# Two modulated layers of state-space, retention and latent-attention mixing with gated feed-forward

A Trainium2 kernel in raw Bass, and a series of changes to it. Each change is traced through the code, then its result is given.

Five engine programs run side by side, each with its own loop over `DEPTH` = 2 layers, and counting semaphores whose targets step by a fixed amount per layer order them. SP loads weight blocks into `stage`, ACT makes their high part, DVE or Pool the low part, and PE multiplies into the eight PSUM banks of `ps`. The middle of a layer goes through six steps `q = 2 * c + g`; at the last one ACT copies the three chunks of keys and values from banks 5, 6 and 7 into `kvt`, Pool scales the values into `vtr`, and PE's four state jobs multiply the two into banks 5 and 6. `kvt` lies on the memory of `xt`, chunk for chunk, and `vtr` on that of `stm`, so waits such as `y_ps` and `scaled` also guard the reuse of memory. For two norms per layer Pool adds up squares that ACT writes, and PE sums Pool's total and the newest square over the partitions into bank 7.

## The inputs

The reference program's inputs, by name, type and shape:

~~~text
x_prompt: float32 [1, 128, 1024]
x_sample: float32 [1, 256, 1024]
c: float32 [1, 1024]
state_ssd: float32 [1, 2, 2, 8, 64, 64]
state_ret: float32 [1, 2, 2, 4, 64, 64]
cache_mla_ckv: float32 [1, 2, 128, 128]
cache_mla_krope: float32 [1, 2, 128, 32]
c_ctx: float32 [1024]
w_ada: float32 [2, 1024, 6144]
b_ada: float32 [2, 6144]
norm1_w: float32 [2, 1024]
w_in: float32 [2, 1024, 2736]
ssd_conv_w: float32 [2, 5, 768]
ssd_conv_b: float32 [2, 768]
ssd_dt_bias: float32 [2, 2, 8]
ssd_A_log: float32 [2, 2, 8]
ssd_D: float32 [2, 8]
ssd_norm_w: float32 [2, 512]
ret_decay_logit: float32 [2, 2, 4]
ret_gn_w: float32 [2, 256]
mla_q_norm_w: float32 [2, 256]
mla_w_uq: float32 [2, 256, 384]
mla_kv_norm_w: float32 [2, 128]
mla_w_ukv: float32 [2, 128, 512]
w_out: float32 [2, 1024, 1024]
norm2_w: float32 [2, 1024]
ffn_w1: float32 [2, 1024, 5632]
ffn_w2: float32 [2, 2816, 1024]
final_norm_w: float32 [1024]
~~~

## The kernel

This version passes the check below. Parts that the changes do not touch are left out, as marked.

~~~python
from contextlib import ExitStack
import numpy as np
import concourse.bass as bass
from concourse import mybir
F32 = mybir.dt.float32
F32R = mybir.dt.float32r
BF16 = mybir.dt.bfloat16
ALU = mybir.AluOpType
ACT = mybir.ActivationFunctionType
AX_X = mybir.AxisListType.X
P = 128
D = 1024
KD = D // P
DEPTH = 2
CTX, LAT = 128, 256
T = CTX + LAT
NCH = T // P
EPS = 1e-6
HS, HSG, NS = 8, 4, 64
HR, HM = 4, 4
RANKQ, RANKKV, ROPE, NOPE = 256, 128, 32, 64
DFF = 2816
KF = DFF // P
KH2 = KF // 2
SCALE = float(NOPE + ROPE) ** -0.5
CONVW = 5
PADT = T + 8
CONVT = T + 4
CS = (0, 132, 260)
LATC = CS[1]
BLK = KD * 2 * P
# ... lines 32 to 34 left out
NB = N_WIN + N_WOUT + N_F1 + N_F2
PART_TILES = 8
TURNS = 5
CW = 32
ADA_BESIDE = {1: (0, 1), 2: (2, 3), 3: (4, 5), 4: (6, 7)}
def ada_order():
    turns = [(0, 1)]
    for layer in range(DEPTH):
        first = 6 * layer
        turns += [(first + 2,), (first + 3, first + 4)] + [(p,) for p in range(first + 5, min(first + 8, 6 * DEPTH))]
    return [(p, k) for turn in turns for k in range(KD) for p in turn]
assert DEPTH == 2
def columns(*widths):
    return np.concatenate([[0], np.cumsum(widths)]).tolist()
(C_N1, C_N2, C_CW, C_CB, C_SN, C_GN, C_QN, C_KN, C_DSK, C_DTB, C_ALOG, C_LGB, C_LGC, C_H0S, C_H0R, C_CKV, C_KR,
 C_UQ, C_UKV, SMALLW) = columns(KD, KD, CONVW * 6, 6, 4, 2, 2, 1, 4, 16, 16, 8, 4, 512, 256, P, P, 768, 512)
(K_ID, K_U, K_L, K_SU, K_SL, K_BD, K_ONE, K_PF, K_PB, K_IP, K_IB, K_COS, K_SIN, K_PERM, K_PC, K_EPS, K_BADA, K_FN,
 K_COND, K_SEL, CONSTW) = columns(*[P] * 11, LAT, LAT, NOPE + ROPE, 2, 1, DEPTH * 48, KD, 2 * KD, HS)
U_RQ, U_RK, U_RV, U_MQ, U_CKV, U_KR, U_Z, U_G = 0, 2, 4, 6, 8, 9, 10, 14
KR0 = NOPE
CUMR = (0, 64, 96)
DVE_STEPS = 74
RSTD = 6
SUMS = KD - 2
ATT = [(c, h) for c in range(NCH) for h in range(HM)]
NATT = len(ATT)
def program(nc, x_d, const_d, small_d, win_d, wdt_d, wout_d, wf1_d, wf2_d, wada_d, y_d, sssd_d, sret_d, ckv_d, kr_d):
    with ExitStack() as ctx:
        def sb(name, shape, dt=F32, stack=ctx):
            return stack.enter_context(nc.sbuf_tensor(name, shape, dt))
        def sem(name):
            return ctx.enter_context(nc.semaphore(name))
        stage_in0 = sem("stage_in0")
        stage_in1 = sem("stage_in1")
        ada_in0 = sem("ada_in0")
        ada_in1 = sem("ada_in1")
# ... lines 71 to 87 left out
        hs_decayed = sem("hs_decayed")
        h0_copied = sem("h0_copied")
        cumt_ps = sem("cumt_ps")
        cumt_hi = sem("cumt_hi")
        cumt_rest = sem("cumt_rest")
        cumt_ready = sem("cumt_ready")
        cc_ready = sem("cc_ready")
        scaled = sem("scaled")
        amat_ready = sem("amat_ready")
        sel_ready = sem("sel_ready")
        fact2 = sem("fact2")
        sq_ready = sem("sq_ready")
        sq_summed = sem("sq_summed")
        gsq_ready = sem("gsq_ready")
        ms_ready = sem("ms_ready")
        ln_ready = sem("ln_ready")
        y0_ready = sem("y0_ready")
        rstd_ready = sem("rstd_ready")
        xn_ready = sem("xn_ready")
        h_whole = sem("h_whole")
        h_hi_ready = sem("h_hi_ready")
        h_ready = sem("h_ready")
        u_ready = sem("u_ready")
        conv_ready = sem("conv_ready")
        v_ready = sem("v_ready")
# ... lines 113 to 199 left out
        ps = ctx.enter_context(nc.psum_tensor("ps", [P, 8, 512], F32))
# ... lines 201 to 257 left out
        def cc(k, n=P):
            return const[:, k:k + n]
        def sc(k, n=1):
            return small[:, k:k + n]
        def spread(ap, n, shape):
            return ap.unsqueeze(len(shape)).to_broadcast([P, *shape[1:], n])
        def over(ap, n):
            return ap.unsqueeze(1).to_broadcast([ap.shape[0], n, ap.shape[1]])
# ... lines 266 to 269 left out
        STATE_JOBS = ((0, 0), (0, 1), (1, 0), (2, 1))
        def beside_ffn(L, j):
            i = nc.s_assert_within(j + L * 2 + (N_F1 // 2 - 4), 1, N_F1 // 2 - 2,
                                   skip_runtime_bounds_check_because="the last layer does one iteration")
            p = nc.s_assert_within(j + L * 6 + 5, 5, 6 * DEPTH - 1,
                                   skip_runtime_bounds_check_because="the last layer does one iteration")
            return i, p, j + L * TURNS + 3
        block = ctx.enter_context(nc.Block())
        @block.sync
        def _(sp):
            def load_ada(p, k, w=1):
                for half in range(w):
                    b = k * w + half
                    sp.wait_ge(ada_used, p * KD + b + 1)
                    sp.dma_start(adas[:, b % 4, :], wada_d[p * KD + b]).then_inc(ada_in[b % 4], 16)
            def load_w(L, n, j, dst, src):
                sp.wait_ge(w_split, L * NB + n + 1)
                sp.dma_start(dst, src).then_inc(stage_in[j], 16)
            sp.dma_start(const[:], const_d).then_inc(const_in, 16)
            sp.dma_start(x[:], x_d).then_inc(x_in, 16)
            with sp.Fori(0, DEPTH) as L:
                load_w(L, 0, 0, stage[:, 0, 0:P], wdt_d[L])
                load_w(L, 1, 1, stage[:, 1, :], win_d[L * (N_WIN - 1)])
                sp.wait_ge(rstd_ready, L * RSTD + 1)
                sp.dma_start(small[:], small_d[L]).then_inc(small_in, 16)
                for n in range(2, N_WIN):
                    load_w(L, n, n % 2, stage[:, n % 2, :], win_d[L * (N_WIN - 1) + (n - 1)])
                    for k in ADA_BESIDE.get(n - 1, ()):
                        load_ada(L * 6 + 2, k)
                    if n == 8:
                        sp.wait_ge(ssd_state, L * 3 + 1)
                        sp.dma_start(sssd_d[L], sout[:].rearrange("p a b -> p (a b)")).then_inc(stored, 16)
                for i in range(2):
                    load_w(L, N_WIN + i, i, stage[:, i, :], wout_d[L * N_WOUT + i])
                for k in range(KD):
                    load_ada(L * 6 + 3, k, 2)
                sp.wait_ge(ret_state, L * 4 + 2)
                sp.dma_start(sret_d[L], rout[:].rearrange("p a b c -> p (a b c)")).then_inc(stored, 16)
                sp.wait_ge(ck_ready, L * 3 + 3)
                sp.dma_start(ckv_d[L], ck[:, 0:CTX]).then_inc(stored, 16)
                sp.dma_start(kr_d[L], u[KR0:KR0 + ROPE, U_KR, 0:CTX]).then_inc(stored, 16)
                for i in range(2, N_WOUT):
                    load_w(L, N_WIN + i, i % 2, stage[:, i % 2, :], wout_d[L * N_WOUT + i])
                for j in range(2):
                    load_w(L, j + N_WIN + N_WOUT, j, stage[:, j, :], wf1_d[L * N_F1 + j])
                def load_up(i):
                    for j in range(2):
                        load_w(L, i * 2 + (j + N_WIN + N_WOUT), j, stage[:, j, :], wf1_d[L * N_F1 + i * 2 + j])
                with sp.Fori(1, L * 2 + (N_F1 // 2 - 4)) as i:
                    load_up(i)
                with sp.Fori(0, 3 - L * 2) as t:
                    i, p, turn = beside_ffn(L, t)
                    load_up(i)
                    sp.wait_ge(rstd_ready, L * RSTD + 7)
                    for k in range(KD):
                        load_ada(p, k)
                load_up(N_F1 // 2 - 1)
                with sp.Fori(0, N_F2 // 2) as i:
                    for j in range(2):
                        load_w(L, i * 2 + (j + N_WIN + N_WOUT + N_F1), j, stage[:, j, 0:F2BLK],
                               wf2_d[L * N_F2 + i * 2 + j])
            for k in range(0, KD, 2):
                sp.wait_ge(y_ready, k + 2)
                sp.dma_start(y_d[:, k:k + 2, :], sq[:, k:k + 2, :]).then_inc(stored, 16)
            sp.wait_ge(stored, 16 * (4 * DEPTH + KD // 2))
        @block.tensor
        def _(pe):
            mm, tp = nc.tensor.matmul, nc.tensor.transpose
            def split_mm(out, lhs, rhs, k, n):
                (ah, al), (bh, bl) = lhs, rhs
                mm(out, ah, bh, start=(k == 0), stop=False)
                mm(out, ah, bl, start=False, stop=False)
                return mm(out, al, bh, start=False, stop=(k == n - 1))
            def wtile(j, t):
                return whi[:, j, t * P:(t + 1) * P], wlo[:, j, t * P:(t + 1) * P]
            def hk(k, a=0, b=T):
                return h_hi[:, k, a:b], h_lo[:, k, a:b]
            def w_ready(L, n):
                pe.wait_ge(w_split, L * NB + n + 3)
            def wide_block(L, n, j):
                w_ready(L, n)
                for s in range(2):
                    for k in range(KD):
                        last = split_mm(ps[:, 2 * j + s, 0:T], wtile(j, 2 * k + s), hk(k), k, KD)
                last.then_inc(w_used, 1)
            def ada_block(p, k, w=1, first=False):
                for half in range(w):
                    b = k * w + half
                    src = adaf[:, b // 4, b % 4] if first and b < 12 else adas[:, b % 4]
                    if not first:
                        pe.wait_ge(ada_in[b % 4], p * 32 + 16 * (b // 4) - 32)
                    elif b % 4 == 0:
                        pe.wait_ge(ada_in[b // 4], 16)
                    for j in range(4):
                        last = mm(ps[j * CW:(j + 1) * CW, 4, half * 256:half * 256 + 256], cond[:, k, :],
                                  src[:, j * 256:(j + 1) * 256], start=(b == 0), stop=(b == w * KD - 1))
                    last.then_inc(ada_used, 1)
            def ada_turn(turn, w=1, bank=4):
                pe.wait_ge(ada_out, turn + 1)
                for i in range(2 * w):
                    last = tp(ps[:, bank, i * P:(i + 1) * P], adac[:, i * P:(i + 1) * P], ident)
                last.then_inc(ada_tr, 1)
            def add_square(first, k):
                pe.wait_ge(sq_ready, first + (k + 1))
                return mm(ps[:, 7, 0:T], ones, sq[:, k, :], start=(k == 0), stop=(k == KD - 1))
            def sum_squares(summed, total, squared, newest):
                pe.wait_ge(sq_summed, summed)
                mm(ps[:, 7, 0:T], ones, total, start=True, stop=False)
                pe.wait_ge(sq_ready, squared)
                mm(ps[:, 7, 0:T], ones, newest, start=False, stop=True).then_inc(ms_ready, 1)
            pe.sem_inc(w_used, 2)
            pe.sem_inc(ada_used, 4)
            for k in range(KD):
                last = add_square(0, k)
            last.then_inc(ms_ready, 1)
            pe.wait_ge(cond_ready, 1)
            for k in range(KD):
                ada_block(0, k, 2, True)
            ada_turn(0, 2)
            with pe.Fori(0, DEPTH) as L:
                w_ready(L, 1)
                for k in range(KD):
# ... lines 392 to 434 left out
                def turn_values(c, bank):
                    for t in range(4):
                        last = tp(ps[:, bank, t * P:t * P + P], v[:, t, CS[c]:CS[c] + P], ident)
                    last.then_inc(tr_ps, 1)
# ... lines 439 to 456 left out
                for c in range(NCH):
                    for g in range(2):
# ... lines 459 to 462 left out
                        mm(ps[:, 7, 0:P], v[rows, 4, CS[c]:CS[c] + P], v[rows, 5, CS[c]:CS[c] + P],
                           start=True, stop=True).then_inc(score_ps, 1)
                        if q:
                            pe.wait_ge(seg_ready, L * 6 + q)
# ... lines 467 to 490 left out
                        if c:
                            pe.wait_ge(qsc_ready, L * 4 + q - 1)
                        pe.wait_ge(prob_ready, L * 6 + q + 1)
                        for pair in range(2):
                            heads = (2 * pair, 2 * pair + 1)
                            outs = [ps[o:o + 64, 4, (2 * g + pair) * P:(2 * g + pair) * P + P] for o in (0, 64)]
                            for hh, out in zip(heads, outs):
                                h = g * HSG + hh
                                last = mm(out, xt[:, c, h * 64:h * 64 + 64], ew[:, q % 2, hh, :], start=True, stop=(c == 0))
                            if c:
                                for hh, out in zip(heads, outs):
                                    s0 = (g * HSG + hh) * 64
                                    last = mm(out, enter[c - 1][:, s0:s0 + 64], ec[:, g, hh, :], start=False, stop=True)
                        last.then_inc(y_ps, 1)
                def mean_square(n, tiles):
                    pe.wait_ge(gsq_ready, L * 4 + n)
                    for m, src in enumerate(tiles):
                        last = mm(ps[:, 7, 0:T], ones, src, start=(m == 0), stop=(m == len(tiles) - 1))
                    last.then_inc(ms_ready, 1)
                for s, (c, d) in enumerate(STATE_JOBS):
                    pe.wait_ge(kv_ready, L * 3 + max(c + 1, min(s + 1, 2)))
                    pe.wait_ge(rvt_ready, L * 4 + s + 1)
                    if s >= 2:
                        pe.wait_ge(ret_state, L * 4 + s - 1)
                    for r in range(HR):
                        o = (r % 2) * 64
                        last = mm(ps[o:o + 64, 5 + s % 2, (r // 2) * 64:(r // 2) * 64 + 64],
                                  kvt[:, c, r * 64:r * 64 + 64], vtr[s % 2][:, r * 64:r * 64 + 64], start=True, stop=True)
                    last.then_inc(rst_ps, 1)
                pe.wait_ge(ssd_y, L * 3 + 3)
                ada_block(L * 6 + 3, 0, 2)
                ada_block(L * 6 + 3, 1, 2)
                pe.wait_ge(ret_state, L * 4 + 4)
# ... lines 524 to 554 left out
                perm = const[hrow, K_PERM:K_PERM + NOPE + ROPE]
                mm(ps[hrow, 5, 0:LAT], perm, u[hrow, U_KR, CTX:T], start=True, stop=True).then_inc(krot_ps, 1)
                pe.wait_ge(ry_taken, L + 1)
                for m in range(2):
# ... lines 559 to 573 left out
                for m in range(2):
                    last = mm(ps[:, m, 0:T], cc(K_BD), ry2[:, m, :], start=True, stop=True)
                last.then_inc(ms_ready, 1)
                ada_block(L * 6 + 3, 6, 2)
                pe.wait_ge(kr_ready, L * 3 + 3)
# ... lines 579 to 606 left out
                def wout_tile(half, m, bank):
                    n = N_WIN + 2 * half + m // 4
                    if m % 4 == 0:
                        w_ready(L, n)
                    for k in range(KW2):
                        last = split_mm(ps[:, bank, 0:T], wtile(n % 2, (m % 4) * KW2 + k), hk(half * KW2 + k), k, KW2)
                    last.then_inc(w_used if m % 4 == 3 else wo_ps, 1)
                def keys(c):
                    return (0, 1) if c == 0 else (CTX, 3)
                for i in range(NATT + 3):
                    if i == 2:
                        ada_turn(L * TURNS + 2, 2)
                    if i < NATT:
# ... lines 620 to 623 left out
                        mm(ps[:, i % 2, 0:nk * P], qh[0:96, h, c * P:c * P + P], kh[0:96, h, k0:k0 + nk * P],
                           start=True, stop=True).then_inc(s_ps, 1)
                    if 0 <= i - 2 < NATT:
                        a = i - 2
# ... lines 628 to 645 left out
                        m = i - 3
                        if m == 0:
                            pe.wait_ge(mix_ready, L * KD + KW2)
                            pe.wait_ge(mod_ready, L * TURNS + 4)
                        if m >= 2:
                            pe.wait_ge(x_ready, L * 24 + m)
                        wout_tile(0, m, 4 if m % 2 else 7)
                pe.wait_ge(mix_ready, L * KD + KD)
                for m in range(KD):
                    if m >= 4:
                        pe.wait_ge(x_ready, L * 24 + 6 + m)
                    wout_tile(1, m, m % 4)
                sum_squares(L * 12 + SUMS, sq[:, 0, :], L * 16 + 2 * KD, sq[:, KD - 1, :])
                def ffn_up(i, j):
                    pe.wait_ge(hid_ready, L * N_F1 + i * 2 + (j + 1))
                    wide_block(L, i * 2 + (j + N_WIN + N_WOUT), j)
                pe.wait_ge(hid_ready, L * N_F1 + 1)
                w_ready(L, N_WIN + N_WOUT)
                for k in range(KD):
                    pe.wait_ge(h_ready, L * 16 + KD + k + 1)
                    for s in range(2):
                        last = split_mm(ps[:, s, 0:T], wtile(0, 2 * k + s), hk(k), k, KD)
                last.then_inc(w_used, 1)
                ffn_up(0, 1)
                with pe.Fori(1, L * 2 + (N_F1 // 2 - 4)) as i:
# ... lines 671 to 682 left out
                for j in range(2):
                    ffn_up(N_F1 // 2 - 1, j)
                def ffn_down(i, m, first=False):
                    pe.wait_ge(x_ready, L * 24 + i * 2 + (2 * KD + m))
                    for j in range(2):
                        if first and j:
                            pe.wait_ge(hid_lo_ready, L * KF + KF)
                        w_ready(L, i * 4 + (2 * m + j + N_WIN + N_WOUT + N_F1))
                        for t in range(KH2):
                            k = j * KH2 + t
                            last = split_mm(ps[:, m, 0:T], wtile(j, t), (hid_hi[:, k, :], hid_lo[:, k, :]), k, KF)
                        last.then_inc(w_used, 1)
                pe.wait_ge(hid_lo_ready, L * KF + KH2)
                ffn_down(0, 0, True)
                ffn_down(0, 1)
                with pe.Fori(1, KD // 2) as i:
                    ffn_down(i, 0)
                    ffn_down(i, 1)
                sum_squares(L * 12 + 2 * SUMS, ny[:, 1, :], L * 16 + 3 * KD, nv[:, 1, :])
        @block.scalar
        def _(act):
            f = nc.scalar.activation
            def split_hi(L, n, j, width=BLK):
                act.wait_ge(w_used, L * NB + n + 1)
                act.wait_ge(stage_in[j], in_stage(L, n))
                f(whi[:, j, 0:width], stage[:, j, 0:width], ACT.Copy).then_inc(w_hi, 1)
            def in_stage(L, n):
                if isinstance(n, tuple):
                    i, k = n
                    return L * (16 * NB // 2) + i * 16 + 16 * (k // 2 + 1)
                return L * (16 * NB // 2) + 16 * (n // 2 + 1)
            def split_hi_at(L, i, k, j, width=BLK):
                act.wait_ge(w_used, L * NB + i * 2 + (k + 1))
                act.wait_ge(stage_in[j], in_stage(L, (i, k)))
                f(whi[:, j, 0:width], stage[:, j, 0:width], ACT.Copy).then_inc(w_hi, 1)
            def rstd(val, src, width, inv):
                act.wait_ge(ms_ready, val)
                act.wait_ge(rstd_ready, val)
                y = ny[:, 0:width, :]
                f(y, src, ACT.Ln, bias=eps, scale=inv).then_inc(ln_ready, 1)
                act.wait_ge(ln_ready, val)
                f(y, y, ACT.Exp, scale=-0.5).then_inc(y0_ready, 1)
            def square(k):
                f(sq[:, k, :], x[:, k, :], ACT.Square).then_inc(sq_ready, 1)
            def modulate(L, half):
                a, b = (8, 0) if half == 0 else (32, 24)
                act.wait_ge(fact1 if half == 0 else fact2, L * 2 + 2)
                for k in range(KD):
                    act.wait_ge(xn_ready, L * 16 + (half * KD + k + 1))
# ... lines 732 to 734 left out
                    act.wait_ge(h_whole, L * 32 + half * 16 + 2 * k + 2)
                    f(h_hi[:, k, :], sq[:, k, :], ACT.Copy).then_inc(h_hi_ready, 1)
                    if half == 1 and k == 3:
                        split_hi(L, N_WIN + 5, 1)
# ... lines 739 to 741 left out
            def ffn_tile(L, i, j, width):
                act.wait_ge(w_used, L * NB + i * 2 + (j + N_WIN + N_WOUT + 3))
                act.wait_ge(hid_ready, L * N_F1 + i * 2 + (j + 1))
                f(ny[:, j, :], ps[:, 2 * j, 0:T], ACT.Silu).then_inc(silu_ready, 1)
                split_hi_at(L, i, N_WIN + N_WOUT + j + 2, j, width)
                act.wait_ge(hid_ready, L * N_F1 + i * 2 + (j + 3))
                f(hid_hi[:, bass.ds(i * 2 + j, 1), :], nt[:, j:j + 1, :], ACT.Copy).then_inc(hid_hi_ready, 1)
            def mix_high(L, k, src):
                if k < 6:
                    act.wait_ge(mix_src, L * 6 + k + 1)
                f(h_hi[:, k, :], src, ACT.Copy).then_inc(mix_hi, 1)
            def use_exp_and_ln():
                nc.scalar.preload_act_table_set("natural_log_exp_and_others")
# ... lines 755 to 764 left out
            with act.Fori(0, DEPTH) as L:
# ... lines 766 to 771 left out
                def silu_channels(t):
                    act.wait_ge(conv_ready, L * 6 + t + 1)
                    f(v[:, t, :], v[:, t, :], ACT.Silu, bias=sc(C_CB + t)).then_inc(v_ready, 1)
                def win_out(n):
                    act.wait_ge(w_used, L * NB + n + 3)
                    if n:
                        b = 2 * (n % 2)
                        if n <= 3:
                            f(upad[:, 2 * n - 2:2 * n, 2:2 + CTX], ps[:, b:b + 2, 0:CTX], ACT.Copy)
                            last = f(upad[:, 2 * n - 2:2 * n, LATC + 2:LATC + 2 + LAT], ps[:, b:b + 2, CTX:T], ACT.Copy)
                        elif n == 8:
                            f(u[:, U_CKV, :], ps[:, b, 0:T], ACT.Copy)
                            last = f(u[:, U_KR, :], ps[:, b + 1, 0:T], ACT.Copy)
                        else:
                            last = f(u[:, 2 * n - 8:2 * n - 6, :], ps[:, b:b + 2, 0:T], ACT.Copy)
                        last.then_inc(u_ready, 1)
                    if 0 < n < N_WIN - 1:
                        split_hi(L, n + 2, n % 2)
# ... lines 790 to 819 left out
                for c in range(NCH):
                    for g in range(2):
                        q = 2 * c + g
                        if c:
                            act.wait_ge(row_ps, L * 6 + q + 1)
                            act.wait_ge(y_ps, L * 6 + q)
                            for d in range(2):
                                half = slice(d * 64, d * 64 + 64)
                                f(ec[half, g].rearrange("p h i -> p (h i)"), ps[half, 5 + d, :], ACT.Exp).then_inc(ec_ready, 1)
                        act.wait_ge(seg_ready, L * 6 + q + 1)
                        w = ew[:, q % 2].rearrange("p h i -> p (h i)")
                        f(w, w, ACT.Exp).then_inc(e_ready, 1)
                        if q == 5:
                            for cr in range(NCH - 1):
                                act.wait_ge(kv_ps, L * 3 + cr + 1)
                                f(kvt[:, cr, :], ps[:, 5 + cr, :], ACT.Copy).then_inc(kv_ready, 1)
                        win_out(6 + q)
                        if q == 5:
                            act.wait_ge(y_ps, L * 6 + 6)
                            act.wait_ge(kv_ps, L * 3 + NCH)
                            f(kvt[:, NCH - 1, :], ps[:, 5 + NCH - 1, :], ACT.Copy).then_inc(kv_ready, 1)
                        if q == 0:
                            for d in range(2):
                                for r in range(HR):
                                    f(rmt[d][:, r % 2, r // 2, :], cc((K_PF, K_PB)[d]), ACT.Exp,
                                      scale=lg[:, d * HR + r:d * HR + r + 1])
# ... lines 846 to 878 left out
                for kt in range(4):
                    act.wait_ge(vm_ps, L * 4 + kt + 1)
                    f(vm[:, kt, :], ps[:, 2 if kt % 2 else 7, 0:256], ACT.Copy).then_inc(vm_ready, 1)
                for i in range(NATT + 2):
                    if i < NATT:
# ... lines 884 to 917 left out
                        ffn_tile(L, i, j, BLK)
                for j in range(2):
                    ffn_tile(L, N_F1 // 2 - 1, j, F2BLK)
                def down_split(i, m):
                    for j in range(2):
                        k = 2 * m + j + N_WIN + N_WOUT + N_F1
                        act.wait_ge(w_used, L * NB + i * 4 + (k + 3))
                        act.wait_ge(stage_in[j], L * (16 * NB // 2) + i * 32 + 16 * (k // 2 + 2))
                        f(whi[:, j, 0:F2BLK], stage[:, j, 0:F2BLK], ACT.Copy).then_inc(w_hi, 1)
                def down_square(i, m, first=False):
                    act.wait_ge(x_ready, L * 24 + i * 2 + (m + 2 + 2 * KD))
                    if not first:
                        act.wait_ge(sq_summed, L * 12 + i * 2 + (m + SUMS - 1))
                    f(nv[:, m, :], x[:, bass.ds(i * 2 + m, 1), :].rearrange("p o t -> p (o t)"), ACT.Square)\
                        .then_inc(sq_ready, 1)
                use_exp_and_ln()
                for m in range(2):
                    down_split(0, m)
                    down_square(0, m, True)
                with act.Fori(1, KD // 2 - 1) as i:
                    for m in range(2):
                        down_split(i, m)
                        down_square(i, m)
                down_split(KD // 2 - 1, 0)
                down_square(KD // 2 - 1, 0)
# ... lines 943 to 945 left out
        def _(dve):
            steps = [0]
            tt, ts, stt = nc.vector.tensor_tensor, nc.vector.tensor_scalar, nc.vector.scalar_tensor_tensor
            def step(L, ins):
                steps[0] += 1
                ins.then_inc(dve_step, 1)
                dve.wait_ge(dve_step, (0 if L is None else L * DVE_STEPS) + steps[0])
            def split_lo(L, n, j, width=BLK):
                if isinstance(n, tuple):
                    dve.wait_ge(w_hi, L * NB + n[0] * 2 + (n[1] + 1))
                else:
                    dve.wait_ge(w_hi, L * NB + (n + 1))
                tt(wlo[:, j, 0:width], stage[:, j, 0:width], whi[:, j, 0:width].bitcast(F32), ALU.subtract)\
                    .then_inc(w_split, 1)
            def ada_rows(p, w=1):
                dve.wait_ge(ada_used, p * KD + w * KD + 4)
                nc.vector.tensor_copy(adac[:, 0:w * 256], ps[:, 4, 0:w * 256]).then_inc(ada_out, 1)
            def ada_mod(turn, p, w=1, bank=4):
# ... lines 964 to 971 left out
                last.then_inc(mod_ready, 1)
            def rstd(L, val, src, width, inv):
                n, y, t = nv[:, 0:width, :], ny[:, 0:width, :], nt[:, 0:width, :]
                dve.wait_ge(ln_ready, val)
# ... lines 976 to 978 left out
                step(L, tt(t, t, n, ALU.mult))
                stt(n, t, 1.5, y, ALU.add, ALU.mult).then_inc(rstd_ready, 1)
                dve.wait_ge(rstd_ready, val + 1)
            def normed(L, half):
                def scaled(k):
                    tt(sq[:, k, :], x[:, k, :], nv[:, 0, :], ALU.mult).then_inc(xn_ready, 1)
                a, b = (8, 0) if half == 0 else (32, 24)
                scaled(0)
                scaled(1)
                for k in range(KD):
                    if k % 2 == 0:
                        dve.wait_ge(xn_ready, L * 16 + (half * KD + k + 1))
                        ts(sq[:, k, 0:CTX], sq[:, k, 0:CTX], modl[:, a + k, 0:1], modl[:, b + k, 0:1], ALU.mult,
                           ALU.add).then_inc(h_whole, 1)
                    if k + 2 < KD:
                        scaled(k + 2)
                    if k == KD - 1:
                        dve.wait_ge(w_split, L * NB + (2 if half == 0 else N_WIN + 5) + 3)
                    dve.wait_ge(h_hi_ready, L * 16 + (half * KD + k + 1))
                    tt(h_lo[:, k, :], sq[:, k, :], h_hi[:, k, :].bitcast(F32), ALU.subtract).then_inc(h_ready, 1)
            def mix_low(L, k, src):
                dve.wait_ge(mix_hi, L * KD + k + 1)
                tt(h_lo[:, k, :], src, h_hi[:, k, :].bitcast(F32), ALU.subtract).then_inc(mix_ready, 1)
            def residual(L, bank, m, gate):
                for s, (t0, t1) in enumerate(((0, CTX), (CTX, T))):
                    xm = x[:, m:m + 1, t0:t1] if isinstance(m, int) else x[:, bass.ds(m, 1), t0:t1]
                    gm = modl[:, gate + m, s:s + 1] if isinstance(m, int) else modl[:, bass.ds(m + gate, 1), s]
                    last = stt(xm, ps[:, bank:bank + 1, t0:t1], gm, xm, ALU.mult, ALU.add)
                last.then_inc(x_ready, 1)
            def wout_residual(L, half, m, bank):
                if m % 4 == 3:
                    dve.wait_ge(w_used, L * NB + N_WIN + 2 * half + m // 4 + 3)
                else:
                    dve.wait_ge(wo_ps, L * 12 + half * 6 + m // 4 * 3 + m % 4 + 1)
                residual(L, bank, m, 16)
            def mixer_gates(L):
                dve.wait_ge(mod_ready, L * TURNS + 3)
                nc.vector.tensor_copy(modl[:, 16:24, :], mod[:, base(L, 16), :]).then_inc(gate1_ready, 1)
                dve.wait_ge(gate1_ready, L + 1)
            def base(L, k):
                return bass.ds(L * 48 + k, 8)
# ... lines 1020 to 1031 left out
            with dve.Fori(0, DEPTH) as L:
# ... lines 1033 to 1061 left out
                step(L, tt(spx[:, 0:48].rearrange("p (c n) -> p c n", c=NCH),
                           ps[:, 5, 0:48].rearrange("p (c n) -> p c n", c=NCH), over(sc(C_DTB, 16), NCH), ALU.add))
                stt(spp[:], spx[:], -1.0, spx[:], ALU.mult, ALU.max).then_inc(abs_ready, 1)
                dve.wait_ge(exps_ready, L * 2 + 2)
                step(L, ts(spq[:], sps[:], 2.0, None, ALU.add))
# ... lines 1067 to 1076 left out
                stt(loga.rearrange("p c d h -> p c (d h)"), dts[:, 0:48].rearrange("p (c n) -> p c n", c=NCH), -1.0,
                    over(expa[:], NCH), ALU.mult, ALU.mult).then_inc(loga_ready, 1)
                ts(lg[:], dts[:, 48:60], -1.0, None, ALU.mult).then_inc(loga_ready, 1)
                conv_pair(2)
                conv_pair(4)
# ... lines 1082 to 1105 left out
                for d, half in enumerate(halves):
                    tt(enter[1 - d][half], enter[1 - d][half], ps[half, 7, :], ALU.add).then_inc(ssd_state, 1)
                split_lo(L, 7, 1)
                ada_rows(L * 6 + 2)
# ... lines 1110 to 1188 left out
                for m in range(4):
                    z = u[:, U_Z + m, :]
                    stt(z, z, sc(C_SN + m), nv[:, 0, :], ALU.mult, ALU.mult).then_inc(mix_src, 1)
                ret_probs(1)
                dve.wait_ge(mix_src, L * 6 + 4)
                rstd(L, L * RSTD + 3, ps[:, 7:8, 0:T], 1, 1.0 / RANKQ)
                for m in range(2):
                    q = u[:, U_MQ + m, :]
                    stt(q, q, sc(C_QN + m), nv[:, 0, :], ALU.mult, ALU.mult).then_inc(qn_ready, 1)
                ret_probs(2)
                for m in range(4):
# ... lines 1200 to 1213 left out
                step(L, tt(kr[rrow, 256:512], u[rrow, U_KR, CTX:T], cos, ALU.mult))
                tt(kr[rrow, 256:512], kr[rrow, 256:512], rt[rrow, 0, :], ALU.add).then_inc(kr_ready, 1)
                dve.wait_ge(kr_ready, L * 3 + 3)
                nc.vector.tensor_copy(kh[rrow, :, :], over(kr[rrow, :], HM)).then_inc(kh_rope, 1)
                mixer_gates(L)
                for hp in range(2):
# ... lines 1220 to 1224 left out
                    step(L, tt(q, q, over(cos, 2), ALU.mult))
                    tt(q, q, rt[rrow], ALU.add).then_inc(q_ready, 1)
                dve.wait_ge(ck_ready, L * 3 + 3)
                rstd(L, L * RSTD + 5, ps[:, 0:2, 0:T], 2, 1.0)
                ada_rows(L * 6 + 3, 2)
                for i in range(NATT + 1):
# ... lines 1231 to 1238 left out
                    if i < NATT:
                        nk = 1 if ATT[i][0] == 0 else 3
                        dve.wait_ge(s_ps, L * NATT + i + 1)
                        step(L, nc.vector.reduce_max(att[:, 0, i:i + 1], ps[:, i % 2, 0:nk * P], AX_X))
                        ts(att[:, 1, i:i + 1], att[:, 0, i:i + 1], -SCALE, None, ALU.mult).then_inc(max_ready, 1)
                    if i >= 1:
                        a = i - 1
# ... lines 1246 to 1248 left out
                        w = pr[:, a % 2, 0:nk * P]
                        ts(w, w, att[:, 3, a:a + 1], None, ALU.mult).then_inc(p_ready, 1)
                    if 0 <= i - 4 < KD:
                        wout_residual(L, 0, i - 4, 7 if i % 2 == 0 else 4)
# ... lines 1253 to 1267 left out
                def ffn_tile(i, j, width):
                    dve.wait_ge(silu_ready, L * N_F1 + i * 2 + (j + 1))
                    tt(nt[:, j, :], ny[:, j, :], ps[:, 2 * j + 1, 0:T], ALU.mult).then_inc(hid_ready, 1)
                    split_lo(L, (i, N_WIN + N_WOUT + j + 2), j, width)
                    dve.wait_ge(hid_hi_ready, L * N_F1 + i * 2 + (j + 1))
# ... lines 1273 to 1306 left out
            for k in range(KD):
                stt(sq[:, k, :], x[:, k, :], cc(K_FN + k, 1), nv[:, 0, :], ALU.mult, ALU.mult).then_inc(y_ready, 1)
        @block.gpsimd
        def _(pool):
            g = nc.gpsimd
            dtv = dts[:, 0:48].rearrange("p (c d h) -> p c d h", c=NCH, d=2)
            def split_lo(L, n, j):
                pool.wait_ge(w_split, L * NB + n + 2)
                pool.wait_ge(w_hi, L * NB + n + 1)
                g.tensor_tensor(wlo[:, j, :], stage[:, j, :], whi[:, j, :].bitcast(F32), ALU.subtract)\
                    .then_inc(w_split, 1)
            with pool.Fori(0, DEPTH) as L:
                for n in (1, 2, 4, 5):
                    split_lo(L, n, n % 2)
                g.tensor_copy(late, small[:, C_H0S:C_H0S + 512]).then_inc(h0_copied, 1)
                pool.wait_ge(tedt_ready, L * 2 + 2)
                pool.wait_ge(tr_ready, L * 4 + 4)
                h8 = "p (h n) -> p h n"
                for s, (c, d) in enumerate(STATE_JOBS):
                    g.tensor_tensor(vte[s].rearrange(h8, h=HS), xt[:, c, :].rearrange(h8, h=HS),
                                    spread(tedt[:, d, c, :], 64, [P, HS]), ALU.mult).then_inc(vte_ready, 1)
                pool.wait_ge(st_ps, L * 4 + 4)
                back = nt[:].rearrange("p a t -> p (a t)")[:, 0:HSG * P].rearrange("p (h i) -> p h i", h=HSG)
                for c in range(NCH):
                    for gr in range(2):
                        q = 2 * c + gr
                        pool.wait_ge(stm_ready, L * 12 + 2 * q + 2)
                        if q >= 2:
                            pool.wait_ge(prob_ready, L * 6 + q - 1)
                        if q:
                            pool.wait_ge(amat_ready, L * 6 + q)
                        for d, out in enumerate((amat[:, q % 2], back)):
                            g.tensor_tensor(out, over(stm[:, d, gr, :], HSG),
                                            spread(dtv[:, c, d, gr * HSG:gr * HSG + HSG], P, [P, HSG]), ALU.mult)\
                                .then_inc(scaled, 1)
                        pool.wait_ge(scaled, L * 12 + 2 * q + 2)
                        g.tensor_tensor(amat[:, q % 2], amat[:, q % 2], back, ALU.add).then_inc(amat_ready, 1)
                pool.wait_ge(rmat_ready, L * 2 + 2)
                pool.wait_ge(amat_ready, L * 6 + 6)
                for s, (c, d) in enumerate(STATE_JOBS):
                    pool.wait_ge(kv_ready, L * 3 + c + 1)
                    if s >= 2:
                        pool.wait_ge(rst_ps, L * 4 + s - 1)
                    g.tensor_tensor(vtr[s % 2].rearrange(h8, h=HR), kvt[:, c, 256:512].rearrange(h8, h=HR),
                                    spread(ter[:, d, :], 64, [P, HR]), ALU.mult).then_inc(rvt_ready, 1)
                pool.wait_ge(y_ps, L * 6 + 6)
                for c in range(1, NCH):
                    if c > 1:
                        pool.wait_ge(ry_ps, L * 3 + c)
                    for d in range(2):
                        g.tensor_tensor(qr[:, d], u[:, U_RQ:U_RQ + 2, c * P:c * P + P], rq[d], ALU.mult)\
                            .then_inc(qr_ready, 1)
                for k in range(1, KD - 1):
                    pool.wait_ge(sq_ready, L * 16 + KD + k + 1)
                    if k > 1:
                        pool.wait_ge(sq_summed, L * 12 + k - 1)
                    g.tensor_tensor(sq[:, 0, :], sq[:, 0, :], sq[:, k, :], ALU.add).then_inc(sq_summed, 1)
                split_lo(L, N_WIN + 5, 1)
                for k in range(1, KD - 1):
                    pool.wait_ge(sq_ready, L * 16 + 2 * KD + k + 1)
                    if k > 1:
                        pool.wait_ge(sq_summed, L * 12 + SUMS + k - 1)
                    g.tensor_tensor(ny[:, 1, :], nv[:, 0, :] if k == 1 else ny[:, 1, :], nv[:, k % 2, :], ALU.add)\
                        .then_inc(sq_summed, 1)
def constants(b_ada, final_w, conds):
    a = np.zeros((P, CONSTW), np.float32)
    t = np.arange(P)
    a[:, K_ID:K_ID + P] = np.eye(P)
    a[:, K_U:K_U + P] = t[:, None] <= t
    a[:, K_L:K_L + P] = t[:, None] >= t
    a[:, K_SU:K_SU + P] = t[:, None] < t
    a[:, K_SL:K_SL + P] = t[:, None] > t
    a[:, K_BD:K_BD + P] = (t[:, None] // 64 == t // 64) / 64.0
    a[:, K_ONE:K_ONE + P] = 1.0
    a[:, K_PF:K_PF + P] = np.maximum(t - t[:, None], 0)
    a[:, K_PB:K_PB + P] = np.maximum(t[:, None] - t, 0)
    a[:, K_IP:K_IP + P] = t + 1
    a[:, K_IB:K_IB + P] = P - t
    a[:, K_PC], a[:, K_PC + 1] = P - 1 - t, t
    a[:, K_EPS] = EPS
    half = ROPE // 2
    inv = np.float32(10000.0) ** (-np.arange(0, half, 2, dtype=np.float32) / np.float32(half))
    pos = np.arange(LAT)
    ar = (pos // 64).astype(np.float32)[:, None] * inv
    ac = (pos % 64).astype(np.float32)[:, None] * inv
    ang = np.concatenate([ar, ar, ac, ac], 1).T
    a[KR0:KR0 + ROPE, K_COS:K_COS + LAT] = np.cos(ang)
    a[KR0:KR0 + ROPE, K_SIN:K_SIN + LAT] = np.sin(ang)
    for m in range(ROPE):
        if m % half < half // 2:
            a[KR0 + m + half // 2, K_PERM + KR0 + m] = -1.0
        else:
            a[KR0 + m - half // 2, K_PERM + KR0 + m] = 1.0
    a[:, K_BADA:K_BADA + DEPTH * 48] = b_ada
    a[:, K_FN:K_FN + KD] = final_w
    a[:, K_COND:K_COND + 2 * KD] = conds
    for r in CUMR:
        a[r:r + HS, K_SEL:K_SEL + HS] = np.eye(HS)
    return a
OUTS = [(P, KD, T), (DEPTH, P, 512), (DEPTH, P, 256), (DEPTH, P, CTX), (DEPTH, ROPE, CTX)]
def kernel(x_prompt, x_sample, c, state_ssd, state_ret, cache_mla_ckv, cache_mla_krope, c_ctx, w_ada, b_ada, norm1_w,
# ... lines 1408 to 1414 left out
    def tiles(a):
        a = arr(a)
        return np.moveaxis(a.reshape(*a.shape[:-1], -1, P), -1, -2)
    def blocks(a, width):
        a = arr(a)
        k, m = a.shape[1] // P, a.shape[2] // width
        return a.reshape(n, k, P, m, width).transpose(0, 3, 2, 1, 4).reshape(n, m, P, k * width)
    def everywhere(a):
        a = arr(a).reshape(n, 1, -1)
        return np.broadcast_to(a, (n, P, a.shape[2]))
    def by_rows(a):
        a = np.moveaxis(arr(a).reshape(n, -1, arr(a).shape[-1] // 2, 2), 1, 2)
        a = np.moveaxis(a, 3, 1).reshape(n, 2, -1)
        return np.repeat(a, 64, axis=1)
# ... lines 1429 to 1458 left out
    for name, a in dict(x=xt, const=const, small=small, win=win, wdt=wdt, wout=wout, wf1=wf1, wf2=wf2,
# ... lines 1460 to 1462 left out
        args.append(nc.dram_tensor(f"{name}_dram", a.shape, mybir.dt.from_np(a.dtype), kind="ExternalInput").ap())
    for i, shape in enumerate(OUTS):
        args.append(nc.dram_tensor(f"out_{i}_dram", shape, F32, kind="ExternalOutput").ap())
# ... lines 1466 to 1475 left out
~~~

## The check

Each version is built for the chip and then run in the instruction-level simulator with its race detector on. The run must end, and the outputs must be finite and agree with the reference within bounds. A version can fail by a data race (a PSUM bank conflict among them), a semaphore race, a deadlock, NaN or inf, wrong values, a read of memory that it has not written, or a refusal by the build. The simulator fills memory that was never written with NaN and refuses most reads of bytes that still belong to an earlier tile.

## Change 1, to the kernel above

~~~diff
--- before.py
+++ after.py
@@ -55,7 +55,6 @@
 CUMR = (0, 64, 96)
 DVE_STEPS = 74
 RSTD = 6
-SUMS = KD - 2
 ATT = [(c, h) for c in range(NCH) for h in range(HM)]
 NATT = len(ATT)
 def program(nc, x_d, const_d, small_d, win_d, wdt_d, wout_d, wf1_d, wf2_d, wada_d, y_d, sssd_d, sret_d, ckv_d, kr_d):
@@ -97,7 +96,7 @@
         sel_ready = sem("sel_ready")
         fact2 = sem("fact2")
         sq_ready = sem("sq_ready")
-        sq_summed = sem("sq_summed")
+        sq_used = sem("sq_used")
         gsq_ready = sem("gsq_ready")
         ms_ready = sem("ms_ready")
         ln_ready = sem("ln_ready")
@@ -369,14 +368,9 @@
                 for i in range(2 * w):
                     last = tp(ps[:, bank, i * P:(i + 1) * P], adac[:, i * P:(i + 1) * P], ident)
                 last.then_inc(ada_tr, 1)
-            def add_square(first, k):
+            def add_square(first, k, src=None):
                 pe.wait_ge(sq_ready, first + (k + 1))
-                return mm(ps[:, 7, 0:T], ones, sq[:, k, :], start=(k == 0), stop=(k == KD - 1))
-            def sum_squares(summed, total, squared, newest):
-                pe.wait_ge(sq_summed, summed)
-                mm(ps[:, 7, 0:T], ones, total, start=True, stop=False)
-                pe.wait_ge(sq_ready, squared)
-                mm(ps[:, 7, 0:T], ones, newest, start=False, stop=True).then_inc(ms_ready, 1)
+                return mm(ps[:, 7, 0:T], ones, sq[:, k, :] if src is None else src, start=(k == 0), stop=(k == KD - 1))
             pe.sem_inc(w_used, 2)
             pe.sem_inc(ada_used, 4)
             for k in range(KD):
@@ -508,7 +502,7 @@
                         last = mm(ps[:, 7, 0:T], ones, src, start=(m == 0), stop=(m == len(tiles) - 1))
                     last.then_inc(ms_ready, 1)
                 for s, (c, d) in enumerate(STATE_JOBS):
-                    pe.wait_ge(kv_ready, L * 3 + max(c + 1, min(s + 1, 2)))
+                    pe.wait_ge(kv_ready, L * 3 + c + 1)
                     pe.wait_ge(rvt_ready, L * 4 + s + 1)
                     if s >= 2:
                         pe.wait_ge(ret_state, L * 4 + s - 1)
@@ -655,7 +649,11 @@
                     if m >= 4:
                         pe.wait_ge(x_ready, L * 24 + 6 + m)
                     wout_tile(1, m, m % 4)
-                sum_squares(L * 12 + SUMS, sq[:, 0, :], L * 16 + 2 * KD, sq[:, KD - 1, :])
+                    if m >= 2:
+                        add_square(L * 16 + KD, m - 2)
+                for k in (KD - 2, KD - 1):
+                    last = add_square(L * 16 + KD, k)
+                last.then_inc(ms_ready, 1)
                 def ffn_up(i, j):
                     pe.wait_ge(hid_ready, L * N_F1 + i * 2 + (j + 1))
                     wide_block(L, i * 2 + (j + N_WIN + N_WOUT), j)
@@ -692,13 +690,20 @@
                             k = j * KH2 + t
                             last = split_mm(ps[:, m, 0:T], wtile(j, t), (hid_hi[:, k, :], hid_lo[:, k, :]), k, KF)
                         last.then_inc(w_used, 1)
+                def next_square(k, slot, start=False, stop=False):
+                    pe.wait_ge(sq_ready, L * 16 + k + (2 * KD + 1))
+                    mm(ps[:, 7, 0:T], ones, nv[:, slot, :], start=start, stop=stop)\
+                        .then_inc(ms_ready if stop else sq_used, 1)
                 pe.wait_ge(hid_lo_ready, L * KF + KH2)
                 ffn_down(0, 0, True)
                 ffn_down(0, 1)
+                next_square(0, 0, start=True)
                 with pe.Fori(1, KD // 2) as i:
                     ffn_down(i, 0)
+                    next_square(i * 2 - 1, 1)
                     ffn_down(i, 1)
-                sum_squares(L * 12 + 2 * SUMS, ny[:, 1, :], L * 16 + 3 * KD, nv[:, 1, :])
+                    next_square(i * 2, 0)
+                next_square(KD - 1, 1, stop=True)
         @block.scalar
         def _(act):
             f = nc.scalar.activation
@@ -927,7 +932,7 @@
                 def down_square(i, m, first=False):
                     act.wait_ge(x_ready, L * 24 + i * 2 + (m + 2 + 2 * KD))
                     if not first:
-                        act.wait_ge(sq_summed, L * 12 + i * 2 + (m + SUMS - 1))
+                        act.wait_ge(sq_used, L * (KD - 1) + i * 2 + (m - 1))
                     f(nv[:, m, :], x[:, bass.ds(i * 2 + m, 1), :].rearrange("p o t -> p (o t)"), ACT.Square)\
                         .then_inc(sq_ready, 1)
                 use_exp_and_ln()
@@ -1356,18 +1361,7 @@
                     for d in range(2):
                         g.tensor_tensor(qr[:, d], u[:, U_RQ:U_RQ + 2, c * P:c * P + P], rq[d], ALU.mult)\
                             .then_inc(qr_ready, 1)
-                for k in range(1, KD - 1):
-                    pool.wait_ge(sq_ready, L * 16 + KD + k + 1)
-                    if k > 1:
-                        pool.wait_ge(sq_summed, L * 12 + k - 1)
-                    g.tensor_tensor(sq[:, 0, :], sq[:, 0, :], sq[:, k, :], ALU.add).then_inc(sq_summed, 1)
                 split_lo(L, N_WIN + 5, 1)
-                for k in range(1, KD - 1):
-                    pool.wait_ge(sq_ready, L * 16 + 2 * KD + k + 1)
-                    if k > 1:
-                        pool.wait_ge(sq_summed, L * 12 + SUMS + k - 1)
-                    g.tensor_tensor(ny[:, 1, :], nv[:, 0, :] if k == 1 else ny[:, 1, :], nv[:, k % 2, :], ALU.add)\
-                        .then_inc(sq_summed, 1)
 def constants(b_ada, final_w, conds):
     a = np.zeros((P, CONSTW), np.float32)
     t = np.arange(P)
~~~

The change drops Pool's running sums, has PE accumulate each square in `ps[:, 7]`, with `sq_used` pacing those in `nv`, and makes PE's state jobs wait for `kv_ready` at `L * 3 + c + 1`. Two things are to be checked: whether the `ps[:, 7]` accumulation stays undisturbed from first square to last, and whether ACT has copied a bank into `kvt` before a state job writes that bank.

Of the eight `add_square(L * 16 + KD, ...)` calls only `k = 0` has `start=True`, and PE's matmuls between them, `wout_tile(1, m, m % 4)`, write banks 0 to 3. Between `next_square(0, 0, start=True)` and `next_square(KD - 1, 1, stop=True)` stand, besides the other squares, only `ffn_down` matmuls, in banks 0 and 1. The sums in bank 7 stay whole.

ACT copies bank 5 into `kvt[:, 0, :]`, then bank 6 into `kvt[:, 1, :]`, and raises `kv_ready` once after each. `STATE_JOBS` gives jobs 0 and 1 the same `c = 0`, so both now wait for `L * 3 + 1`. Job 0 writes bank 5, whose copy that count covers. Job 1 writes bank `5 + s % 2` = 6, whose copy is the second increment.

Job 1's other wait, `rvt_ready`, comes from Pool, which for this job also asked `kv_ready` only for `L * 3 + 1`. The `ret_state` wait starts at `s >= 2`. PE may therefore write bank 6 while ACT still reads it, which the Trainium skill's page "PSUM — Partial Sum Buffer" describes as a hardware collision.

Verdict: it fails with a data race.

Result: the version failed with a data race.

~~~text
PsumBankConflict: PSUM bank conflict (core 0): PE WRITE(ps) and the earlier Activation READ(ps) both use PSUM bank 6, partitions 0-31, and nothing orders them: the earlier instruction is Activation instruction #113 and engine PE is only synchronized with Activation instructions through #112. Two engines may not access one 2048-byte PSUM bank within the same 32-partition quadrant at the same time, reads included and whether or not their bytes overlap (here partitions 0-127 on Activation and 0-63 on PE): the bank is one single-ported RAM per partition and the hardware does not arbitrate. On trn2 the NEFF runs to completion and NRT reports TRAINIUM_NC_ERROR_TYPE_PSUM_COLLISION (NRT_EXEC_COMPLETED_WITH_ERR, code 1004), a colliding read can return corrupted data and a colliding Activation or DVE write is mostly dropped; measured for every pairing of a PE write, an Activation read or write and a DVE read or write in one block, clean across quadrants and across banks. Order the two with a semaphore wait, or put them on different banks. (neuron-cc's scheduler fences such pairs, in a pass concourse does not run; Tile serializes the accesses to each PSUM bank.)
[cut]
~~~

## Change 2, to the kernel above

~~~diff
--- before.py
+++ after.py
@@ -55,7 +55,6 @@
 CUMR = (0, 64, 96)
 DVE_STEPS = 74
 RSTD = 6
-SUMS = KD - 2
 ATT = [(c, h) for c in range(NCH) for h in range(HM)]
 NATT = len(ATT)
 def program(nc, x_d, const_d, small_d, win_d, wdt_d, wout_d, wf1_d, wf2_d, wada_d, y_d, sssd_d, sret_d, ckv_d, kr_d):
@@ -97,7 +96,7 @@
         sel_ready = sem("sel_ready")
         fact2 = sem("fact2")
         sq_ready = sem("sq_ready")
-        sq_summed = sem("sq_summed")
+        sq_used = sem("sq_used")
         gsq_ready = sem("gsq_ready")
         ms_ready = sem("ms_ready")
         ln_ready = sem("ln_ready")
@@ -369,14 +368,9 @@
                 for i in range(2 * w):
                     last = tp(ps[:, bank, i * P:(i + 1) * P], adac[:, i * P:(i + 1) * P], ident)
                 last.then_inc(ada_tr, 1)
-            def add_square(first, k):
+            def add_square(first, k, src=None):
                 pe.wait_ge(sq_ready, first + (k + 1))
-                return mm(ps[:, 7, 0:T], ones, sq[:, k, :], start=(k == 0), stop=(k == KD - 1))
-            def sum_squares(summed, total, squared, newest):
-                pe.wait_ge(sq_summed, summed)
-                mm(ps[:, 7, 0:T], ones, total, start=True, stop=False)
-                pe.wait_ge(sq_ready, squared)
-                mm(ps[:, 7, 0:T], ones, newest, start=False, stop=True).then_inc(ms_ready, 1)
+                return mm(ps[:, 7, 0:T], ones, sq[:, k, :] if src is None else src, start=(k == 0), stop=(k == KD - 1))
             pe.sem_inc(w_used, 2)
             pe.sem_inc(ada_used, 4)
             for k in range(KD):
@@ -655,7 +649,11 @@
                     if m >= 4:
                         pe.wait_ge(x_ready, L * 24 + 6 + m)
                     wout_tile(1, m, m % 4)
-                sum_squares(L * 12 + SUMS, sq[:, 0, :], L * 16 + 2 * KD, sq[:, KD - 1, :])
+                    if m >= 2:
+                        add_square(L * 16 + KD, m - 2)
+                for k in (KD - 2, KD - 1):
+                    last = add_square(L * 16 + KD, k)
+                last.then_inc(ms_ready, 1)
                 def ffn_up(i, j):
                     pe.wait_ge(hid_ready, L * N_F1 + i * 2 + (j + 1))
                     wide_block(L, i * 2 + (j + N_WIN + N_WOUT), j)
@@ -692,13 +690,20 @@
                             k = j * KH2 + t
                             last = split_mm(ps[:, m, 0:T], wtile(j, t), (hid_hi[:, k, :], hid_lo[:, k, :]), k, KF)
                         last.then_inc(w_used, 1)
+                def next_square(k, slot, start=False, stop=False):
+                    pe.wait_ge(sq_ready, L * 16 + k + (2 * KD + 1))
+                    mm(ps[:, 7, 0:T], ones, nv[:, slot, :], start=start, stop=stop)\
+                        .then_inc(ms_ready if stop else sq_used, 1)
                 pe.wait_ge(hid_lo_ready, L * KF + KH2)
                 ffn_down(0, 0, True)
                 ffn_down(0, 1)
+                next_square(0, 0, start=True)
                 with pe.Fori(1, KD // 2) as i:
                     ffn_down(i, 0)
+                    next_square(i * 2 - 1, 1)
                     ffn_down(i, 1)
-                sum_squares(L * 12 + 2 * SUMS, ny[:, 1, :], L * 16 + 3 * KD, nv[:, 1, :])
+                    next_square(i * 2, 0)
+                next_square(KD - 1, 1, stop=True)
         @block.scalar
         def _(act):
             f = nc.scalar.activation
@@ -927,7 +932,7 @@
                 def down_square(i, m, first=False):
                     act.wait_ge(x_ready, L * 24 + i * 2 + (m + 2 + 2 * KD))
                     if not first:
-                        act.wait_ge(sq_summed, L * 12 + i * 2 + (m + SUMS - 1))
+                        act.wait_ge(sq_used, L * (KD - 1) + i * 2 + (m - 1))
                     f(nv[:, m, :], x[:, bass.ds(i * 2 + m, 1), :].rearrange("p o t -> p (o t)"), ACT.Square)\
                         .then_inc(sq_ready, 1)
                 use_exp_and_ln()
@@ -1342,9 +1347,9 @@
                         pool.wait_ge(scaled, L * 12 + 2 * q + 2)
                         g.tensor_tensor(amat[:, q % 2], amat[:, q % 2], back, ALU.add).then_inc(amat_ready, 1)
                 pool.wait_ge(rmat_ready, L * 2 + 2)
-                pool.wait_ge(amat_ready, L * 6 + 6)
+                pool.wait_ge(kv_ready, L * 3 + 3)
+                pool.wait_ge(prob_ready, L * 6 + 6)
                 for s, (c, d) in enumerate(STATE_JOBS):
-                    pool.wait_ge(kv_ready, L * 3 + c + 1)
                     if s >= 2:
                         pool.wait_ge(rst_ps, L * 4 + s - 1)
                     g.tensor_tensor(vtr[s % 2].rearrange(h8, h=HR), kvt[:, c, 256:512].rearrange(h8, h=HR),
@@ -1356,18 +1361,7 @@
                     for d in range(2):
                         g.tensor_tensor(qr[:, d], u[:, U_RQ:U_RQ + 2, c * P:c * P + P], rq[d], ALU.mult)\
                             .then_inc(qr_ready, 1)
-                for k in range(1, KD - 1):
-                    pool.wait_ge(sq_ready, L * 16 + KD + k + 1)
-                    if k > 1:
-                        pool.wait_ge(sq_summed, L * 12 + k - 1)
-                    g.tensor_tensor(sq[:, 0, :], sq[:, 0, :], sq[:, k, :], ALU.add).then_inc(sq_summed, 1)
                 split_lo(L, N_WIN + 5, 1)
-                for k in range(1, KD - 1):
-                    pool.wait_ge(sq_ready, L * 16 + 2 * KD + k + 1)
-                    if k > 1:
-                        pool.wait_ge(sq_summed, L * 12 + SUMS + k - 1)
-                    g.tensor_tensor(ny[:, 1, :], nv[:, 0, :] if k == 1 else ny[:, 1, :], nv[:, k % 2, :], ALU.add)\
-                        .then_inc(sq_summed, 1)
 def constants(b_ada, final_w, conds):
     a = np.zeros((P, CONSTW), np.float32)
     t = np.arange(P)
~~~

The change moves the sums of squares from Pool to accumulating PE matmuls and makes Pool wait once for all of `kv_ready` and `prob_ready`, instead of `amat_ready` and per-chunk `kv_ready`, before writing `vtr`. Two things are to be checked: whether Pool's new waits can be met and order all that `vtr` depends on, and whether `sq_used` protects each `nv` slot until PE has read it.

The third `kv_ready` is ACT's copy of chunk 2, behind `y_ps` at `L * 6 + 6`. PE raises that `y_ps` after its own `prob_ready` wait at `L * 6 + 6` and asks for `rvt_ready` only afterwards, in the state jobs. The state jobs raise neither `w_used` nor `kv_ps`, for which ACT also waits ahead of that copy, and Pool's six `amat` rounds lie ahead of its waits, so both can be met. Three `kv_ready` cover every `kvt` chunk. Pool waits for `prob_ready` at `L * 6 + q - 1` before rewriting `amat[:, q % 2]`, so count 6 means that the last `amat` was finished and used. `scaled` at `L * 12 + 12` ended the reads of `stm`, and `rst_ps` guards each `vtr` slot.

`next_square` reads slot `k % 2`. The seven calls without `stop` raise `sq_used`, matching `L * (KD - 1)`. ACT rewrites a slot with square `k = i * 2 + m` after `k - 1` increments, the count of matmul `k - 2`, the slot's last reader. The eighth raises `ms_ready`, which ACT awaits in `rstd`. Matmuls complete in program order (the Trainium skill, "TensorE: Matmul & The Clock Gate"), so both slots are free by then.

Verdict: it passes the check.

Result: the version passed the check.

## Change 3, on top of change 2

~~~diff
--- before.py
+++ after.py
@@ -501,8 +501,8 @@
                     for m, src in enumerate(tiles):
                         last = mm(ps[:, 7, 0:T], ones, src, start=(m == 0), stop=(m == len(tiles) - 1))
                     last.then_inc(ms_ready, 1)
+                pe.wait_ge(kv_ready, L * 3 + 3)
                 for s, (c, d) in enumerate(STATE_JOBS):
-                    pe.wait_ge(kv_ready, L * 3 + max(c + 1, min(s + 1, 2)))
                     pe.wait_ge(rvt_ready, L * 4 + s + 1)
                     if s >= 2:
                         pe.wait_ge(ret_state, L * 4 + s - 1)
@@ -1347,9 +1347,9 @@
                         pool.wait_ge(scaled, L * 12 + 2 * q + 2)
                         g.tensor_tensor(amat[:, q % 2], amat[:, q % 2], back, ALU.add).then_inc(amat_ready, 1)
                 pool.wait_ge(rmat_ready, L * 2 + 2)
-                pool.wait_ge(kv_ready, L * 3 + 3)
-                pool.wait_ge(prob_ready, L * 6 + 6)
+                pool.wait_ge(amat_ready, L * 6 + 6)
                 for s, (c, d) in enumerate(STATE_JOBS):
+                    pool.wait_ge(kv_ready, L * 3 + c + 1)
                     if s >= 2:
                         pool.wait_ge(rst_ps, L * 4 + s - 1)
                     g.tensor_tensor(vtr[s % 2].rearrange(h8, h=HR), kvt[:, c, 256:512].rearrange(h8, h=HR),
~~~

The change makes PE wait once for all three `kv_ready` increments before the state jobs and returns Pool to waiting on `amat_ready` and per-chunk `kv_ready`. Two things are to be checked: whether ACT can reach the third `kv_ready` without any PE work that follows the wait, and whether Pool's waits order its `vtr` writes after every earlier access to that memory.

After the copies of chunks 0 and 1, ACT waits for `w_used` in `win_out(11)`, then for `y_ps` at `L * 6 + 6` and `kv_ps` at `L * 3 + NCH`. PE raises the sixth `y_ps` on the last line of its `q` loop, directly ahead of the new wait. In the version it starts from, job 0 waits for `rvt_ready`, which Pool raises only after `kv_ready` at `L * 3 + 3`. The third `kv_ready` therefore needs no state job and nothing behind them, and the new wait can be met.

Pool's last reads of `stm`, the memory of `vtr`, are the multiplies counted by `scaled`, awaited at `L * 12 + 12` in round `q = 5`. The wait for `amat_ready` at `L * 6 + 6` then covers all six adds. The Trainium skill's "GPSIMD Engine Reference" says that consecutive Pool instructions are no barrier between the cores; these waits supply one. The operand `kvt[:, c, 256:512]` is copied by count `c + 1`. Jobs 2 and 3 reuse `vtr[0]` and `vtr[1]` after `rst_ps` at `L * 4 + 1` and `L * 4 + 2`, PE's jobs 0 and 1.

Verdict: it passes the check.

Result: the version passed the check.

## Change 4, on top of change 3

~~~diff
--- before.py
+++ after.py
@@ -501,8 +501,8 @@
                     for m, src in enumerate(tiles):
                         last = mm(ps[:, 7, 0:T], ones, src, start=(m == 0), stop=(m == len(tiles) - 1))
                     last.then_inc(ms_ready, 1)
-                pe.wait_ge(kv_ready, L * 3 + 3)
                 for s, (c, d) in enumerate(STATE_JOBS):
+                    pe.wait_ge(kv_ready, L * 3 + max(c + 1, min(s + 1, 2)))
                     pe.wait_ge(rvt_ready, L * 4 + s + 1)
                     if s >= 2:
                         pe.wait_ge(ret_state, L * 4 + s - 1)
~~~

The change replaces PE's single wait for all three `kv_ready` increments with a wait in each state job at `L * 3 + max(c + 1, min(s + 1, 2))`. Two things are to be checked: whether ACT has finished reading banks 5 and 6 into `kvt` before a state job writes them, and whether ACT's read of `ps[:, 7]` into `kvt` precedes PE's next write there.

ACT's copies read bank 5, bank 6 and bank 7 in that order, and raise `kv_ready` to `L * 3 + 1`, `L * 3 + 2` and `L * 3 + 3`. The new expression gives jobs 0 to 3 the counts 1, 2, 2 and 3. Job 0 writes bank 5 after count 1, and job 1 writes bank 6 after count 2, so each bank has been read out first. Jobs 2 and 3 return to banks 5 and 6 and also wait for `ret_state` at `L * 4 + 1` and `L * 4 + 2`. The operands are chunks 0, 0, 1 and 2, which need counts 1, 1, 2 and 3, and these are covered too.

Bank 7 is read by the copy that raises the third `kv_ready`. From `if c:` at `q = 5` to job 3 all PE lines are printed: the `y` matmuls write bank 4, the jobs write banks 5 and 6, and `mean_square`, which writes bank 7, is only defined there. Job 3 waits for `L * 3 + 3`, so whatever PE writes to bank 7 behind the jobs comes after ACT's read.

Verdict: it passes the check.

Result: the version passed the check.
